# A change to a kernel

A Trainium2 kernel in Tile for eight cores. Each change is traced through the code before it is run; then its result is given, and at the end why.

## The inputs

From the reference program:

~~~python
D_MODEL = 1024
BATCH = 1
SEQ = 1024
DEPTH = 1
GRID_W = 64
CTX_LEN = 256
N_MIXERS = 4
EPS = 1e-6
N_MOD = 6
FNET_GROUPS = 4
FNET_GROUP_DIM = D_MODEL // FNET_GROUPS
NA_HEADS = 16
NA_HEAD_DIM = D_MODEL // NA_HEADS
NA_WIN_ROWS = 8
NA_WIN_COLS = 16
SG_CHUNK = 128
SG_GROUPS = 4
SG_DIM = D_MODEL
SG_GROUP_DIM = SG_DIM // SG_GROUPS
ATT_HEADS = 16
ATT_KV_HEADS = 4
ATT_GROUP = ATT_HEADS // ATT_KV_HEADS
ATT_HEAD_DIM = D_MODEL // ATT_HEADS
ATT_Q_BLOCK = 128
ROPE_THETA = 10000.0
FFN_DIM = 2816
FFN_CONV = 3
kernel_name = "hybrid_interleaved_diffusion_trunk"
_drawn_inputs = setup_float32
def setup_float32(seed: int = 0) -> dict:
    key = jax.random.key(0)
    ks = iter(jax.random.split(key, 32))
    D = D_MODEL
    inv = D ** -0.5
    n_a, n_b, n_c, n_d = (_layers_using(m) for m in range(N_MIXERS))
    qkv_dim = (ATT_HEADS + 2 * ATT_KV_HEADS) * ATT_HEAD_DIM
    return {
        "x": _normal(next(ks), (BATCH, SEQ, D), 1.0),
        "c": _normal(next(ks), (BATCH, D), 1.0),
        "ctx": _normal(next(ks), (BATCH, CTX_LEN, D), 1.0),
        "c_ctx": _normal(next(ks), (D,), 1.0),
        "w_mod": _normal(next(ks), (DEPTH, D, N_MOD * D), 0.5 * inv),
        "b_mod": _normal(next(ks), (DEPTH, N_MOD * D), 0.01),
        "g_norm_mix": 1.0 + _normal(next(ks), (DEPTH, D), 0.02),
        "g_norm_ffn": 1.0 + _normal(next(ks), (DEPTH, D), 0.02),
        "w_ffn_up": _normal(next(ks), (DEPTH, D, 2 * FFN_DIM), inv),
        "w_ffn_conv": _normal(next(ks), (DEPTH, FFN_CONV, FFN_DIM), FFN_CONV ** -0.5),
        "b_ffn_conv": _normal(next(ks), (DEPTH, FFN_DIM), 0.01),
        "w_ffn_down": _normal(next(ks), (DEPTH, FFN_DIM, D), FFN_DIM ** -0.5),
        "w_fnet_out": _normal(next(ks), (n_a, D, D), inv),
        "w_na_qkv": _normal(next(ks), (n_b, D, 3 * D), inv),
        "na_rel_bias": _normal(next(ks), (n_b, NA_HEADS, 2 * NA_WIN_ROWS - 1, 2 * NA_WIN_COLS - 1), 0.1),
        "w_na_out": _normal(next(ks), (n_b, D, D), inv),
        "w_sg_in": _normal(next(ks), (n_c, D, 2 * SG_DIM), inv),
        "g_sg_v": 1.0 + _normal(next(ks), (n_c, SG_DIM), 0.02),
        "w_sg_spatial": _normal(next(ks), (n_c, SG_GROUPS, SG_CHUNK, SG_CHUNK), SG_CHUNK ** -0.5),
        "b_sg_spatial": 1.0 + _normal(next(ks), (n_c, SG_GROUPS, SG_CHUNK), 0.01),
        "w_sg_out": _normal(next(ks), (n_c, SG_DIM, D), SG_DIM ** -0.5),
        "w_att_qkv": _normal(next(ks), (n_d, D, qkv_dim), inv),
        "g_att_q": 1.0 + _normal(next(ks), (n_d, ATT_HEAD_DIM), 0.02),
        "g_att_k": 1.0 + _normal(next(ks), (n_d, ATT_HEAD_DIM), 0.02),
        "w_att_out": _normal(next(ks), (n_d, ATT_HEADS * ATT_HEAD_DIM, D), (ATT_HEADS * ATT_HEAD_DIM) ** -0.5),
        "g_final": 1.0 + _normal(next(ks), (D,), 0.02),
    }
def setup_float32(seed=0):
    import zlib
    import numpy as np
    out = dict(_drawn_inputs(seed))
    spreads = {}
    factors = {'b_mod': 5.031, 'g_norm_mix': 8.0, 'g_norm_ffn': 8.0, 'b_ffn_conv': 47.9, 'g_final': 8.168}
    for name, (base, spread) in spreads.items():
        noise = np.random.default_rng([zlib.crc32(name.encode()), seed]).standard_normal(out[name].shape)
        drawn = base * np.exp(spread * noise) if base else spread * noise
        out[name] = jnp.asarray(drawn.astype(out[name].dtype))
    for name, factor in factors.items():
        out[name] = (out[name] * factor).astype(out[name].dtype)
    return out
def setup_inputs():
    return {k: jnp.asarray(v).astype(jnp.bfloat16) for k, v in setup_float32(0).items()}
~~~

## The kernel

This version passes the check below.

~~~python
import numpy as np
import ml_dtypes
from concourse import mybir
import concourse.bass as bass
BF = mybir.dt.bfloat16
F32 = mybir.dt.float32
ACT = mybir.ActivationFunctionType
ALU = mybir.AluOpType
ENG = mybir.EngineType
EPS = 1e-6
L = 1024
D = 1024
FF = 2816
FC = FF // 8
MT = (128, 128, 96)
def input_shard_spec():
    eight = ("core_a", "core_b", "hbm")
    return {
        "x": (None, None, eight),
        "g_norm_mix": (None, None),
        "w_ffn_conv": (None, None, eight),
        "b_ffn_conv": (None, eight),
        "w_ffn_down": (None, None, ("core_b", "hbm")),
        "g_final": (("core_b", "hbm"),),
    }
def _trig(l, k):
    th = 2 * np.pi * ((l[..., None].astype(np.int64) * k) % L) / L
    return np.cos(th) / 32.0, np.sin(th) / 32.0
def _seq_odd():
    p = np.arange(128)[:, None]
    l = np.concatenate([2 * p + q for q in range(2)], axis=1)
    c, s = _trig(l, 2 * np.arange(256) + 1)
    return np.concatenate([c, s], axis=2).astype(ml_dtypes.bfloat16)
def _seq_even():
    p = np.arange(128)[:, None]
    l = np.concatenate([2 * p + q for q in range(2)], axis=1)
    c0, s0 = _trig(l, 4 * np.arange(129))
    c2, s2 = _trig(l, 4 * np.arange(128) + 2)
    return np.concatenate([c0, s0, c2, s2], axis=2).astype(ml_dtypes.bfloat16)
def _chan_basis():
    ch = np.arange(128)[:, None]
    j = np.arange(256)[None, :]
    th = 2 * np.pi * ((ch * j) % 256) / 256
    m = np.stack([np.cos(th), -np.sin(th)], axis=1) / 16.0
    return np.ascontiguousarray(m).astype(ml_dtypes.bfloat16)
def _misc():
    p = np.arange(128)
    return np.eye(128).astype(ml_dtypes.bfloat16)
def kernel(tc, ins, outs):
    nc = tc.nc
    out = outs[0]
    so_d = nc.inline_tensor(_seq_odd(), name="seq_odd")
    se_d = nc.inline_tensor(_seq_even(), name="seq_even")
    chan_d = nc.inline_tensor(_chan_basis(), name="chan_basis")
    misc_d = nc.inline_tensor(_misc(), name="misc_const")
    hrd = nc.dram_tensor("hrd", [8, 64, 256], BF)
    rg = [list(range(8))]
    mm = nc.tensor.matmul
    V, S, G, SP = nc.vector, nc.scalar, nc.gpsimd, nc.sync
    with (
        tc.sbuf_pool(name="sb", bufs=1) as sb,
        tc.psum_pool(name="pa", bufs=6) as pa,
        tc.psum_pool(name="pb", bufs=2) as pbk,
        tc.manual_schedule(),
    ):
        def bank(name, dt=F32):
            return pa.tile([128, 512 if dt == F32 else 1024], dt, name=name, tag="a")
        def ybank(name, dt=F32):
            return pbk.tile([128, 512 if dt == F32 else 1024], dt, name=name, tag="b")
        def tile(shape, dt, name):
            return sb.tile(shape, dt, name=name)
        def after(insts, *deps):
            for inst in insts if isinstance(insts, list) else [insts]:
                for d in deps:
                    tc.add_manual_dep(
                        inst.ins, d.ins.name,
                        mybir.DependencyInfo(mybir.DependencyClass.Sync, mybir.DependencyReason.DATA),
                        reason="pace")
            return insts
        xs = sb.tile([128, 8, 128], BF, name="xs", tag="x8")
        cv = tile([128, 8], BF, "cv")
        sodd = tile([128, 2, 512], BF, "sodd")
        seven = tile([128, 2, 514], BF, "seven")
        chanb = tile([128, 2, 2, 256], BF, "chanb")
        ident = tile([128, 128], BF, "ident")
        wma = tile([128, 8, 256], BF, "wma")
        wmb = tile([128, 8, 384], BF, "wmb")
        wmc = tile([128, 8, 128], BF, "wmc")
        vecs = tile([64, 128], BF, "vecs")
        wout = sb.tile([128, 4, 8, 256], BF, name="wout", tag="w16")
        wu = tile([128, 8, 2, FC], BF, "wu")
        wd = tile([128, 22, 256], BF, "wd")
        cvw = tile([4, FC], BF, "cvw")
        gfb = tile([128, 256], BF, "gfb")
        ssum = tile([128, 8], F32, "ssum")
        ssall = tile([128, 8, 8], F32, "ssall")
        mao = tile([128, 2], F32, "mao")
        maa = tile([128, 8, 2], F32, "maa")
        mbo = [tile([128, 3], F32, "mbo"), tile([128, 1], F32, "mco")]
        mba = [tile([128, 8, 3], F32, "mba"), tile([128, 8, 1], F32, "mca")]
        xr = tile([128, 8, 128], BF, "xr")
        pq = tile([128, 2, 1024], BF, "pq")
        pqr = tile([128, 8, 2, 128], BF, "pqr")
        hd = tile([128, 8, 128], BF, "hd")
        aT = tile([128, 4, 8, 2, 128], BF, "aT")
        hrow = tile([64, 2, 1024], BF, "hrow")
        hres = tile([128, 4, 256], BF, "hres")
        gt2d = tile([16, 2, 1024], BF, "gt2d")
        gt2q = tile([128, 256], BF, "gt2q")
        mTa = [tile([128, 8, 4, 128], BF, f"mTa{m}") for m in range(2)]
        mTb = tile([128, 4, 6, 128], BF, "mTb")
        fins = [tile([128, 1, 8, 129], F32, f"fin{c}") for c in range(3)] + [tile([128, 2, 8, 65], F32, "fin3")]
        xin = ins["x"][0].rearrange("(b p q) c -> p b q c", b=4, q=2)
        wmr = ins["w_mod"][0].rearrange("(p k) c -> p k c", k=8)
        pidg = G.partition_id()
        for h in range(2):
            SP.dma_start(out=xs[:, 4 * h:4 * h + 4], in_=xin[:, 2 * h:2 * h + 2])
        SP.dma_start(out=ident[:], in_=misc_d[:, :])
        SP.dma_start(out=cv[:], in_=ins["c"][0].rearrange("(p k) -> p k", k=8))
        SP.dma_start(out=vecs[56:64], in_=ins["g_norm_ffn"][0].rearrange("(n p) -> n p", p=128))
        wma_src = wmr[:, :, bass.ds(pidg * 256, 256)]
        for h in range(2):
            G.dma_start(out=wma[:, 4 * h:4 * h + 4], in_=wma_src[:, 4 * h:4 * h + 4])
        pid = SP.partition_id()
        sgn = tile([128, 2, 256], BF, "sgn")
        ones = tile([128, 128], BF, "ones")
        gpad = tile([128, 3, 1026], BF, "gpad")
        tmp = tile([128, 1], F32, "tmp")
        V.memset(ones[:], 1.0)
        V.memset(tmp[:], 0.0)
        epsc = tile([128, 1], F32, "epsc")
        V.memset(epsc[:], EPS)
        V.memset(gpad[:, :, 0:1026:1025], 0.0)
        def warm(n):
            w = ybank("warm")
            for _ in range(n):
                mm(w[:, 0:128], ones[:], ones[:], start=True, stop=True)
        shared = [ssall[:], maa[:], mba[0][:], mba[1][:], xr[:], pqr[:], aT[:], hrd[:, :, :], gt2q[:]]
        shared += [mTa[0][:], mTa[1][:], mTb[:]] + [f[:] for f in fins]
        with tc.collective(replica_groups=rg, shared_outs=shared, sems=28) as cc:
            sems = iter(cc.sems)
            def bcast(dst, src, acquire, **kw):
                s = next(sems)
                inc = cc.remote_dma_broadcast_einops(dst, src, remote_sem=s, **kw)
                cc.wait_inc(s, inc, acquire=[acquire])
            S.activation(tmp[:], tmp[:], ACT.Silu)
            S.dma_start(out=vecs[0:48], in_=ins["b_mod"][0].rearrange("(n p) -> n p", p=128))
            S.dma_start(out=vecs[48:56], in_=ins["g_norm_mix"][0].rearrange("(n p) -> n p", p=128))
            warm(24)
            cs = tile([128, 8], BF, "cs")
            junk = tile([128, 128], BF, "junk")
            junk2 = tile([128, 128], BF, "junk2")
            pidv = V.partition_id()
            st = {}
            for k in (0, 1, 4, 5):
                st[k] = V.scalar_tensor_tensor(
                    junk2[:], xs[:, k], 1.0 / D, xs[:, k], ALU.mult, ALU.mult, accum_out=ssum[:, k:k + 1])
            for k in (2, 3, 6, 7):
                st[k] = S.activation(junk[:], xs[:, k], ACT.Square, scale=D ** -0.5, accum_out=ssum[:, k:k + 1])
            S.activation(cs[:], cv[:], ACT.Silu)
            S.activation(tmp[:], epsc[:], ACT.Sqrt)
            after(SP.dma_start(out=sodd[:], in_=so_d[:, :, :]), st[5])
            SP.dma_start(out=seven[:], in_=se_d[:, :, :])
            SP.dma_start(out=chanb[:, 0], in_=chan_d[:, :, :])
            bcast(ssall[:], ssum[:], ssall[:], repeat="R p f -> S p R f")
            bcast(xr[:], xs[:], xr[:], rearrange="R p S c -> S p R c")
            warm(25)
            map_ = bank("map")
            for j in range(2):
                for k in range(8):
                    mm(map_[:, j:j + 1], wma[:, k, 128 * j:128 * (j + 1)], cs[:, k:k + 1],
                       start=(k == 0), stop=(k == 7))
            vps_ = bank("vecp", BF)
            nc.tensor.transpose(vps_[:, 0:64], vecs[:], ident[0:64, 0:64])
            sstot = tile([128, 8], F32, "sstot")
            V.tensor_reduce(sstot[:], ssall[:].rearrange("p r k -> p k r"), mybir.AxisListType.X, ALU.add)
            rs1 = tile([128, 8], F32, "rs1")
            S.activation(rs1[:], sstot[:], ACT.Sqrt, bias=epsc[:])
            rsi = V.reciprocal(rs1[:], rs1[:])
            maoi = S.activation(mao[:], map_[:, 0:2], ACT.Copy)
            vcol = tile([128, 64], F32, "vcol")
            S.activation(vcol[:], vps_[:, 0:64], ACT.Copy)
            bcast(maa[:], mao[:], maa[:], repeat="R p f -> S p R f")
            def load_wmb():
                return SP.dma_start(out=wmb[:], in_=wmr[:, :, bass.ds(pid * 384 + 2048, 384)])
            def load_wmc():
                return SP.dma_start(out=wmc[:], in_=wmr[:, :, bass.ds(pid * 128 + 5120, 128)])
            wor = ins["w_fnet_out"][0].rearrange("(k p) (b c) -> p b k c", p=128, b=4)
            wur = ins["w_ffn_up"][0].rearrange("(k p) c -> p k c", p=128)
            def load_wout(b, h):
                return SP.dma_start(out=wout[:, b, 4 * h:4 * h + 4], in_=wor[:, b, 4 * h:4 * h + 4])
            def load_wu(k):
                return [
                    SP.dma_start(out=wu[:, k:k + 2, h], in_=wur[:, k:k + 2, bass.ds(pid * FC + FF * h, FC)])
                    for h in range(2)
                ]
            load_wout(0, 0)
            load_wmb()
            dpre = tile([128, 4], F32, "dpre")
            G.tensor_scalar(dpre[:, 0:1], vcol[:, bass.ds(pidg + 8, 1)], 1.0, None, ALU.add)
            G.tensor_copy(dpre[:, 1:2], vcol[:, bass.ds(pidg + 48, 1)])
            G.tensor_scalar(dpre[:, 2:3], vcol[:, bass.ds(pidg + 48, 1)], -1.0, None, ALU.mult)
            G.tensor_copy(dpre[:, 3:4], vcol[:, bass.ds(pidg, 1)])
            xn = tile([128, 8, 128], BF, "xn")
            for q in range(4, 6):
                S.activation(xn[:, q], xs[:, q], ACT.Copy, scale=rs1[:, q:q + 1])
            V.tensor_tensor(
                xn[:, 0:4], xs[:, 0:4], rs1[:, 0:4].unsqueeze(2).to_broadcast([128, 4, 128]), ALU.mult)
            for q in range(6, 8):
                V.tensor_scalar(xn[:, q], xs[:, q], rs1[:, q:q + 1], None, ALU.mult)
            G.memset(sgn[:, :, 0:256:2], 1.0)
            G.memset(sgn[:, :, 1:256:2], -1.0)
            G.tensor_tensor(chanb[:, 1], chanb[:, 0], sgn[:], ALU.mult)
            xo = tile([128, 4, 128], BF, "xo")
            xe = tile([128, 4, 128], BF, "xe")
            xee = tile([128, 2, 128], BF, "xee")
            xeo = tile([128, 2, 128], BF, "xeo")
            xoi = V.tensor_tensor(xo[:], xn[:, 0:4], xn[:, 4:8], ALU.subtract)
            V.tensor_tensor(xe[:], xn[:, 0:4], xn[:, 4:8], ALU.add)
            V.tensor_tensor(xee[:], xe[:, 0:2], xe[:, 2:4], ALU.add)
            V.tensor_tensor(xeo[:], xe[:, 0:2], xe[:, 2:4], ALU.subtract)
            po_c, po_s, pe_c, pe_s = bank("po_c"), bank("po_s"), bank("pe_c"), bank("pe_s")
            nxo = tile([128, 2, 128], BF, "nxo")
            S.activation(nxo[:], xo[:, 2:4], ACT.Copy, scale=-1.0)
            def odd0(dst, c0):
                for q in range(2):
                    mm(dst[:, 0:256], xo[:, q], sodd[:, q, c0:c0 + 256], start=(q == 0), stop=False)
            def odd1(dst, c1, r, other, stop):
                for q in range(2):
                    mm(dst[:, r:256:2], other[:, q], sodd[:, q, c1 + r:c1 + 256:2], start=False,
                       stop=(stop and q == 1))
            odd0(po_c, 0)
            odd0(po_s, 256)
            odd1(po_s, 0, 0, xo[:, 2:4], False)
            odd1(po_c, 256, 1, xo[:, 2:4], False)
            odd1(po_c, 256, 0, nxo, True)
            odd1(po_s, 0, 1, nxo, True)
            dcol = tile([128, 3], F32, "dcol")
            maf = maa[:].rearrange("p r j -> p (r j)")
            for i in range(2):
                V.scalar_tensor_tensor(
                    dcol[:, i:i + 1], maf[:, bass.ds(pidv + 8, 1)], dpre[:, 0:1], dpre[:, i + 1:i + 2], ALU.add, ALU.mult)
            V.tensor_scalar(dcol[:, 2:3], maf[:, bass.ds(pidv, 1)], dpre[:, 3:4], 32.0, ALU.add, ALU.mult)
            for dst, src, a, b in (
                (pe_c[:, 0:257:2], xee, 0, 129), (pe_c[:, 1:257:2], xeo, 258, 386),
                (pe_s[:, 0:257:2], xee, 129, 258), (pe_s[:, 1:257:2], xeo, 386, 514),
            ):
                for q in range(2):
                    mm(dst, src[:, q], seven[:, q, a:b], start=(q == 0), stop=(q == 1))
            dp, dn = dcol[:, 0:1], dcol[:, 1:2]
            P, Q = pq[:, 0], pq[:, 1]
            Pv = P.rearrange("c (b q p) -> c q b p", b=4, q=2)
            Qv = Q.rearrange("c (b q p) -> c q b p", b=4, q=2)
            def two(ap):
                return ap.rearrange("c (b p) -> c b p", b=2)
            def rev(ps, hi):
                return two(ps[:, hi:hi - 256:-1] if hi >= 256 else ps[:, hi::-1])
            S.activation(Pv[:, 1, 0:2], two(po_c[:, 0:256]), ACT.Copy, scale=dp)
            S.activation(Pv[:, 1, 2:4], rev(po_c, 255), ACT.Copy, scale=dp)
            S.activation(Pv[:, 0, 0:2], two(pe_c[:, 0:256]), ACT.Copy, scale=dp)
            S.activation(Pv[:, 0, 2:4], rev(pe_c, 256), ACT.Copy, scale=dp)
            ev1 = S.activation(P[:, 0:1], pe_c[:, 0:1], ACT.Identity, scale=dp, bias=dcol[:, 2:3])
            V.tensor_scalar(Qv[:, 1, 0:2], two(po_s[:, 0:256]), dp, None, ALU.mult)
            V.tensor_scalar(Qv[:, 1, 2:4], rev(po_s, 255), dn, None, ALU.mult)
            V.tensor_scalar(Qv[:, 0, 0:2], two(pe_s[:, 0:256]), dp, None, ALU.mult)
            ev2 = V.tensor_scalar(Qv[:, 0, 2:4], rev(pe_s, 256), dn, None, ALU.mult)
            bcast(pqr[:], pq[:].rearrange("p q (s t) -> p q s t", s=8), pqr[:], rearrange="R p q S t -> S p R q t")
            after(load_wout(0, 1), ev1, ev2)
            load_wout(1, 0)
            def mods(i):
                w, nj = ((wmb, 3), (wmc, 1))[i]
                mbp = ybank("mbp")
                for j in range(nj):
                    for k in range(8):
                        mm(mbp[:, j:j + 1], w[:, k, 128 * j:128 * (j + 1)], cs[:, k:k + 1],
                           start=(k == 0), stop=(k == 7))
                mi = S.activation(mbo[i][:], mbp[:, 0:nj], ACT.Copy)
                bcast(mba[i][:], mbo[i][:], mba[i][:], repeat="R p f -> S p R f")
                return mi
            def mod_cols(i, c0, n):
                mB = tile([128, n], F32, f"mB{i}")
                V.tensor_tensor(mB[:], mba[i][:].rearrange("p r j -> p (r j)"), vcol[:, c0:c0 + n], ALU.add)
                return mB
            warm(20)
            mi = mods(0)
            after(load_wout(1, 1), mi)
            for b in range(2, 4):
                for h in range(2):
                    load_wout(b, h)
            SP.dma_start(out=cvw[0:3], in_=ins["w_ffn_conv"][0])
            SP.dma_start(out=cvw[3:4], in_=ins["b_ffn_conv"][:, :])
            for k in (0, 2, 4):
                load_wu(k)
            load_wmc()
            xtp = bank("xtp", BF)
            for k in range(8):
                nc.tensor.transpose(xtp[:, 128 * k:128 * (k + 1)], xr[:, k], ident[:])
            xT = tile([128, 1024], BF, "xT")
            V.tensor_copy(xT[:], xtp[:])
            warm(3)
            fT = tile([128, 8, 128], BF, "fT")
            for h in range(4):
                fp = bank("fp")
                for jj in range(2):
                    j = 2 * h + jj
                    n = 0
                    for i in range(2):
                        for s in range(2):
                            mm(fp[:, 128 * jj:128 * (jj + 1)], chanb[:, i, s, 128 * jj:128 * (jj + 1)],
                               pqr[:, 2 * h + i, s], start=(n == 0), stop=(n == 3))
                            n += 1
                fo = fT[:, 2 * h:2 * h + 2].rearrange("p a b -> p (a b)")
                if h % 2 == 0:
                    S.activation(fo, fp[:, 0:256], ACT.Copy)
                else:
                    V.tensor_copy(fo, fp[:, 0:256])
            mA = mod_cols(0, 16, 24)
            d2 = tile([128, 8], F32, "d2")
            V.scalar_tensor_tensor(d2[:], mA[:, 16:24], 1.0, vcol[:, 56:64], ALU.add, ALU.mult)
            hT = tile([128, 8, 128], BF, "hT")
            hsq = tile([128, 8, 128], BF, "hsq")
            kb = {(w, m, hh): None for (w, m) in ((0, 0), (0, 1), (0, 2)) for hh in range(2)}
            aTv = aT[:].rearrange("c g (b q) o p -> c g o b p q", q=2)
            def up(ps, w, m, n, k, hh):
                mm(ps[0:n, :], wu[:, k, w, 128 * m:128 * m + n],
                   aTv[:, k // 2, k % 2, 2 * hh:2 * hh + 2], start=(k == 0), stop=(k == 7))
            def kstep(k):
                for (w, m, hh) in kb:
                    if kb[w, m, hh] is None:
                        kb[w, m, hh] = bank("kb")
                    up(kb[w, m, hh], w, m, MT[m], k, hh)
            hD = tile([128, 8, 128], BF, "hD")
            hn = tile([128, 8, 128], BF, "hn")
            rsc = tile([128, 1], BF, "rsc")
            std2 = tile([128, 1], F32, "std2")
            gt2w = sb.tile([128, 8, 128], BF, name="gt2w", tag="x8")
            cw = tile([128, 3, 4], F32, "cw")
            hTs = []
            for o in range(8):
                yp = ybank("yp")
                for j in range(8):
                    mm(yp[:, 0:128], wout[:, o // 2, j, 128 * (o % 2):128 * (o % 2) + 128], fT[:, j],
                       start=(j == 0), stop=(j == 7))
                hTs.append(
                    V.scalar_tensor_tensor(hT[:, o], yp[:, 0:128], mA[:, o:o + 1], xT[:, 128 * o:128 * (o + 1)], ALU.mult, ALU.add))
                S.activation(hsq[:, o], hT[:, o], ACT.Square, scale=D ** -0.5)
                V.tensor_scalar(hD[:, o], hT[:, o], d2[:, o:o + 1], None, ALU.mult)
            warm(8)
            msp = bank("msp")
            for o in range(8):
                mm(msp[:, 0:1], hsq[:, o], ones[:, 0:1], start=(o == 0), stop=(o == 7))
            S.activation(std2[:], msp[:, 0:1], ACT.Sqrt, bias=epsc[:])
            with nc.allow_low_precision(reason="one bf16 factor per token"):
                V.reciprocal(rsc[:], std2[:])
            warm(9)
            rsb = ybank("rsb")
            mm(rsb[:, 0:128], rsc[:].to_broadcast([128, 128]), ident[:], start=True, stop=True)
            for o0, n in ((0, 1), (1, 1), (2, 2), (4, 2), (6, 2)):
                s2 = slice(o0, o0 + n)
                V.tensor_tensor(
                    hn[:, s2], hD[:, s2], rsb[:, 0:128].unsqueeze(1).to_broadcast([128, n, 128]), ALU.mult)
                if n == 1:
                    hd_ = V.tensor_scalar(hd[:, o0], hn[:, o0], mA[:, 8 + o0:9 + o0], None, ALU.add)
                else:
                    hd_ = V.tensor_tensor(
                        hd[:, s2], hn[:, s2], mA[:, 8 + o0:8 + o0 + n].unsqueeze(2).to_broadcast([128, n, 128]),
                        ALU.add)
                dst = aT[:, o0 // 2, :, o0 % 2:o0 % 2 + n]
                bcast(dst, hd[:, s2], dst, repeat="R p o t -> S p R o t")
            after(load_wu(6), hd_)
            wdr = ins["w_ffn_down"][0].rearrange("(r x) f -> x r f", r=8)
            wdl = [SP.dma_start(out=wd[:, 8 * m:8 * m + 8], in_=wdr[128 * m:128 * (m + 1)]) for m in range(2)]
            for r in range(8):
                SP.dma_start(
                    out=wd[16 * r:16 * (r + 1), 16:22],
                    in_=wdr[256:352, r].rearrange("(i s) f -> s i f", s=16))
            SP.dma_start(out=gfb[:], in_=ins["g_final"][:].unsqueeze(0).to_broadcast([128, 256]))
            for j in range(2):
                htp = bank("htp", BF)
                for o in range(8):
                    nc.tensor.transpose(htp[0:64, 128 * o:128 * (o + 1)], hT[:, o, j::2], ident[:])
                S.activation(hrow[:, j], htp[0:64], ACT.Copy)
            def aux(k):
                if k == 0:
                    after(wdl, mods(1))
                    S.activation(tmp[:], tmp[:], ACT.Silu)
                    mC = mod_cols(1, 40, 8)
                    G.tensor_tensor(
                        gt2w[:], ident[:].unsqueeze(1).to_broadcast([128, 8, 128]),
                        mC[:].unsqueeze(2).to_broadcast([128, 8, 128]), ALU.mult)
                if k == 4:
                    for h in range(2):
                        gp = ybank("gp")
                        mm(gp[:], ones[:], gt2w[:, 4 * h:4 * h + 4].rearrange("p a b -> p (a b)"),
                           start=True, stop=True)
                        S.activation(
                            gt2d[:, :, 512 * h:512 * (h + 1)], gp[0:16].unsqueeze(1).to_broadcast([16, 2, 512]), ACT.Copy)
                    bcast(gt2q[:], gt2d[:].rearrange("p j (u f) -> p (j u) f", u=4), gt2q[:],
                          rearrange="R t S f -> S (R t) f")
                    bcast(hrd[:, :, :], hrow[:].rearrange("p j (u f) -> p (j u) f", u=4), hrd[:, :, :],
                          rearrange="R k S f -> S R k f")
                    for r in range(8):
                        h, b, q = r // 4, r // 2 % 2, r % 2
                        SP.dma_start(
                            out=hres[64 * q + 32 * b:64 * q + 32 * b + 32, 2 * h:2 * h + 2],
                            in_=hrd[r].rearrange("(t e) f -> t e f", e=2))
                if k == 3:
                    cp = ybank("cp")
                    for m, n in enumerate(MT):
                        mm(cp[0:n, 4 * m:4 * m + 4], cvw[:, 128 * m:128 * m + n], ident[0:4, 0:4],
                           start=True, stop=True)
                    V.tensor_copy(cw[:, 0:2].rearrange("p m j -> p (m j)"), cp[:, 0:8])
                    V.tensor_copy(cw[0:96, 2], cp[0:96, 8:12])
            warm(5)
            for k in range(8):
                kstep(k)
                aux(k)
            def wd_scale(eng, a, b):
                eng.tensor_tensor(
                    wd[:, a:b], wd[:, a:b], gt2q[:].unsqueeze(1).to_broadcast([128, b - a, 256]), ALU.mult)
            wd_scale(V, 0, 8)
            wd_scale(G, 8, 16)
            wd_scale(G, 16, 22)
            mTd = sb.tile([128, 2, 8, 4, 128], BF, name="mTd", tag="w16")
            mTe = tile([96, 8, 4, 128], BF, "mTe")
            mds = [mTd[:, 0], mTd[:, 1], mTe[:]]
            sgs = {}
            def g_evict(m, n, ps):
                for hh in range(2):
                    S.activation(gpad[0:n, m, 1 + 512 * hh:513 + 512 * hh], ps[hh][0:n, :], ACT.Copy)
            cs3 = {}
            hs = [slice(512 * h, 512 * (h + 1)) for h in range(2)]
            def conv_scale(m, h):
                n = MT[m]
                c = [sb.tile([128, 512], BF, name=f"c{j}", tag=f"c{j}", bufs=3) for j in range(3)]
                cs3[m, h] = c
                o = 512 * h
                S.activation(c[2][0:n], gpad[0:n, m, o + 2:o + 514], ACT.Copy, scale=cw[0:n, m, 2:3])
                V.tensor_scalar(c[0][0:n], gpad[0:n, m, o:o + 512], cw[0:n, m, 0:1], None, ALU.mult)
                V.tensor_scalar(c[1][0:n], gpad[0:n, m, o + 1:o + 513], cw[0:n, m, 1:2], None, ALU.mult)
            def conv_add(m, h):
                n = MT[m]
                c = cs3[m, h]
                V.tensor_tensor(c[1][0:n], c[0][0:n], c[1][0:n], ALU.add)
                V.tensor_tensor(c[2][0:n], c[2][0:n], c[1][0:n], ALU.add)
            def silu(m, h):
                n = MT[m]
                sgs[m, h] = sb.tile([128, 512], BF, name="sg", tag="sg", bufs=6)
                S.activation(sgs[m, h][0:n], cs3[m, h][2][0:n], ACT.Silu, bias=cw[0:n, m, 3:4])
            def gate(m, h, ps):
                n = MT[m]
                def v(ap):
                    return ap.rearrange("p (k g q) -> p g q k", g=4, q=2)
                V.tensor_tensor(
                    mds[m][:, 4 * h:4 * h + 4, 0].rearrange("p g (q k) -> p g q k", q=2),
                    v(ps[0:n, :]), v(sgs[m, h][0:n]), ALU.mult)
            def dup(m, a, b):
                n = MT[m]
                V.tensor_copy(
                    mds[m][:, a:b, 1:4], mds[m][:, a:b, 0:1].to_broadcast([n, b - a, 3, 128]))
            def up_inner(m, h, bk):
                ps = bk("ui")
                for k in range(8):
                    up(ps, 1, m, MT[m], k, h)
                return ps
            def ship(m, h):
                dup(m, 4 * h, 4 * h + 4)
                dst = mTa[m][:, :, 2 * h:2 * h + 2]
                bcast(dst, mds[m].rearrange("p (c j) u t -> p c (j u) t", j=2)[:, 2 * h:2 * h + 2], dst,
                      rearrange="R p c S t -> S p R c t")
            def ship2(c):
                dup(2, 2 * c, 2 * c + 2)
                bcast(mTb[:, c], mTe[:, 2 * c:2 * c + 2].rearrange("p j u t -> p (j u) t"), mTb[:, c],
                      rearrange="R (i s) S t -> S (R s) i t", sizes={"s": 16})
            yps = {}
            def cols(c, a):
                n = 256 if c < 3 else 128
                return n, slice(n * a, n * (a + 1))
            def down01(c, a, bk):
                n, f = cols(c, a)
                yps[c, a] = bk("yps")
                for m in range(2):
                    for r in range(8):
                        mm(yps[c, a][:, 0:n], mTa[m][:, r, c], wd[:, 8 * m + r, f], start=(m == 0 and r == 0), stop=False)
            def down2(c, a):
                n, f = cols(c, a)
                for i in range(6):
                    mm(yps[c, a][:, 0:n], mTb[:, c, i], wd[:, 16 + i, f], start=False, stop=(i == 5))
            junk3 = tile([128, 256], BF, "junk3")
            def emit(c):
                w = 1 if c < 3 else 2
                n = 256 // w
                for a in range(w):
                    f = slice(n * a, n * (a + 1))
                    zt = tile([128, n // 2 + 1], F32, f"zt{c}{a}")
                    z = tile([128, n], BF, f"z{c}{a}")
                    V.tensor_tensor(z[:], yps[c, a][:, 0:n], hres[:, c, f], ALU.add)
                    V.tensor_tensor(zt[:, 0:n // 2].bitcast(BF), z[:], gfb[:, f], ALU.mult)
                    S.activation(
                        junk3[:, 0:n], z[:], ACT.Square, scale=D ** -0.5, accum_out=zt[:, n // 2:n // 2 + 1])
                    bcast(fins[c][:, a], zt[:], fins[c][:, a], repeat="R p f -> S p R f")
            outr = out[0].rearrange("(h k e j q) f -> h e q k j f", h=2, e=2, j=2, q=2)
            def finish(c):
                w = 1 if c < 3 else 2
                n = 256 // w
                ss = tile([128, 2], F32, f"ss{c}")
                V.tensor_reduce(
                    ss[:], fins[c][:, :, :, n // 2].rearrange("p a (j u) -> p j a u", j=2), mybir.AxisListType.XY, ALU.add)
                S.activation(ss[:], ss[:], ACT.Sqrt, bias=epsc[:])
                V.reciprocal(ss[:], ss[:])
                ot = sb.tile([128, 2, 1024], BF, name="ot", tag="ot", bufs=3)
                o = outr[c // 2, c % 2]
                for j in range(2):
                    V.tensor_scalar(
                        ot[:, j].rearrange("p (u w f) -> p w u f", u=4, w=w),
                        fins[c][:, :, 4 * j:4 * j + 4, 0:n // 2].bitcast(BF),
                        ss[:, j:j + 1], None, ALU.mult)
                    if c == 3:
                        for q, e in enumerate((SP, G)):
                            e.dma_start(out=o[q, :, j], in_=ot[64 * q:64 * (q + 1), j])
                if c < 3:
                    for q in range(2):
                        SP.dma_start(out=o[q], in_=ot[64 * q:64 * (q + 1)])
            g_evict(0, 128, [kb[0, 0, 0], kb[0, 0, 1]])
            conv_scale(0, 0)
            g_evict(1, 128, [kb[0, 1, 0], kb[0, 1, 1]])
            conv_add(0, 0)
            conv_scale(1, 0)
            silu(0, 0)
            conv_add(1, 0)
            g_evict(2, 96, [kb[0, 2, 0], kb[0, 2, 1]])
            vs = {}
            vs[0, 0] = up_inner(0, 0, ybank)
            gate(0, 0, vs[0, 0])
            ship(0, 0)
            conv_scale(2, 0)
            silu(1, 0)
            conv_add(2, 0)
            vs[1, 0] = up_inner(1, 0, ybank)
            gate(1, 0, vs[1, 0])
            ship(1, 0)
            silu(2, 0)
            vs[2, 0] = up_inner(2, 0, bank)
            gate(2, 0, vs[2, 0])
            ship2(0)
            ship2(1)
            vs[0, 1] = up_inner(0, 1, bank)
            for m in range(2):
                conv_scale(m, 1)
                conv_add(m, 1)
                silu(m, 1)
            down01(0, 0, bank)
            down2(0, 0)
            vs[1, 1] = up_inner(1, 1, bank)
            emit(0)
            conv_scale(2, 1)
            conv_add(2, 1)
            silu(2, 1)
            S.activation(tmp[:], epsc[:], ACT.Sqrt)
            for m in range(2):
                gate(m, 1, vs[m, 1])
                ship(m, 1)
            vs[2, 1] = up_inner(2, 1, bank)
            gate(2, 1, vs[2, 1])
            ship2(2)
            ship2(3)
            down01(1, 0, ybank)
            down2(1, 0)
            finish(0)
            emit(1)
            down01(2, 0, bank)
            down2(2, 0)
            emit(2)
            finish(1)
            for a in range(2):
                down01(3, a, bank)
                down2(3, a)
            emit(3)
            finish(2)
            finish(3)
~~~

## The check

Each version is built for the chip and then run in the instruction-level simulator with its race detector on. The run must end, and the outputs must be finite and agree with the reference within bounds. A version can fail by a data race, a semaphore race, a deadlock, NaN or inf, wrong values, a read of memory that it has not written, or a refusal by the build. The simulator fills memory that was never written with NaN and refuses most reads of bytes that still belong to an earlier tile. Tile gives a tile its slot at its first write; tiles of one tag take their slots in the order in which the code first writes them, while other ready work may be reordered; a deadlock over slots is found when the kernel is built.

## Change 1, to the kernel above

~~~diff
--- before.py
+++ after.py
@@ -105,7 +105,7 @@
         aT = tile([128, 4, 8, 2, 128], BF, "aT")
         hrow = tile([64, 2, 1024], BF, "hrow")
         hres = tile([128, 4, 256], BF, "hres")
-        gt2d = tile([16, 2, 1024], BF, "gt2d")
+        gt2s = tile([128, 2, 128], BF, "gt2s")
         gt2q = tile([128, 256], BF, "gt2q")
         mTa = [tile([128, 8, 4, 128], BF, f"mTa{m}") for m in range(2)]
         mTb = tile([128, 4, 6, 128], BF, "mTb")
@@ -146,6 +146,8 @@
             S.activation(tmp[:], tmp[:], ACT.Silu)
             S.dma_start(out=vecs[0:48], in_=ins["b_mod"][0].rearrange("(n p) -> n p", p=128))
             S.dma_start(out=vecs[48:56], in_=ins["g_norm_mix"][0].rearrange("(n p) -> n p", p=128))
+            S.dma_start(out=cvw[0:3], in_=ins["w_ffn_conv"][0])
+            S.dma_start(out=cvw[3:4], in_=ins["b_ffn_conv"][:, :])
             warm(24)
             cs = tile([128, 8], BF, "cs")
             junk = tile([128, 128], BF, "junk")
@@ -189,12 +191,14 @@
             wur = ins["w_ffn_up"][0].rearrange("(k p) c -> p k c", p=128)
             def load_wout(b, h):
                 return SP.dma_start(out=wout[:, b, 4 * h:4 * h + 4], in_=wor[:, b, 4 * h:4 * h + 4])
+            def load_wout2(b, j):
+                return SP.dma_start(out=wout[:, b, j:j + 2], in_=wor[:, b, j:j + 2])
             def load_wu(k):
                 return [
                     SP.dma_start(out=wu[:, k:k + 2, h], in_=wur[:, k:k + 2, bass.ds(pid * FC + FF * h, FC)])
                     for h in range(2)
                 ]
-            load_wout(0, 0)
+            after(load_wout(0, 0), maoi)
             load_wmb()
             dpre = tile([128, 4], F32, "dpre")
             G.tensor_scalar(dpre[:, 0:1], vcol[:, bass.ds(pidg + 8, 1)], 1.0, None, ALU.add)
@@ -265,8 +269,16 @@
             V.tensor_scalar(Qv[:, 0, 0:2], two(pe_s[:, 0:256]), dp, None, ALU.mult)
             ev2 = V.tensor_scalar(Qv[:, 0, 2:4], rev(pe_s, 256), dn, None, ALU.mult)
             bcast(pqr[:], pq[:].rearrange("p q (s t) -> p q s t", s=8), pqr[:], rearrange="R p q S t -> S p R q t")
-            after(load_wout(0, 1), ev1, ev2)
+            load_wout2(0, 4)
+            after(load_wout2(0, 6), ev1, ev2)
             load_wout(1, 0)
+            cw = tile([128, 3, 4], F32, "cw")
+            cp = bank("cp")
+            for m, n in enumerate(MT):
+                mm(cp[0:n, 4 * m:4 * m + 4], cvw[:, 128 * m:128 * m + n], ident[0:4, 0:4],
+                   start=True, stop=True)
+            V.tensor_copy(cw[:, 0:2].rearrange("p m j -> p (m j)"), cp[:, 0:8])
+            V.tensor_copy(cw[0:96, 2], cp[0:96, 8:12])
             def mods(i):
                 w, nj = ((wmb, 3), (wmc, 1))[i]
                 mbp = ybank("mbp")
@@ -277,18 +289,16 @@
                 mi = S.activation(mbo[i][:], mbp[:, 0:nj], ACT.Copy)
                 bcast(mba[i][:], mbo[i][:], mba[i][:], repeat="R p f -> S p R f")
                 return mi
-            def mod_cols(i, c0, n):
-                mB = tile([128, n], F32, f"mB{i}")
+            def mod_cols(i, c0, n, dt=F32):
+                mB = tile([128, n], dt, f"mB{i}")
                 V.tensor_tensor(mB[:], mba[i][:].rearrange("p r j -> p (r j)"), vcol[:, c0:c0 + n], ALU.add)
                 return mB
-            warm(20)
+            warm(16)
             mi = mods(0)
             after(load_wout(1, 1), mi)
             for b in range(2, 4):
                 for h in range(2):
                     load_wout(b, h)
-            SP.dma_start(out=cvw[0:3], in_=ins["w_ffn_conv"][0])
-            SP.dma_start(out=cvw[3:4], in_=ins["b_ffn_conv"][:, :])
             for k in (0, 2, 4):
                 load_wu(k)
             load_wmc()
@@ -333,18 +343,24 @@
             hn = tile([128, 8, 128], BF, "hn")
             rsc = tile([128, 1], BF, "rsc")
             std2 = tile([128, 1], F32, "std2")
-            gt2w = sb.tile([128, 8, 128], BF, name="gt2w", tag="x8")
-            cw = tile([128, 3, 4], F32, "cw")
             hTs = []
-            for o in range(8):
-                yp = ybank("yp")
-                for j in range(8):
+            def ymm(yp, o, a, b):
+                for j in range(a, b):
                     mm(yp[:, 0:128], wout[:, o // 2, j, 128 * (o % 2):128 * (o % 2) + 128], fT[:, j],
                        start=(j == 0), stop=(j == 7))
-                hTs.append(
-                    V.scalar_tensor_tensor(hT[:, o], yp[:, 0:128], mA[:, o:o + 1], xT[:, 128 * o:128 * (o + 1)], ALU.mult, ALU.add))
-                S.activation(hsq[:, o], hT[:, o], ACT.Square, scale=D ** -0.5)
-                V.tensor_scalar(hD[:, o], hT[:, o], d2[:, o:o + 1], None, ALU.mult)
+            for o0, cutj in ((0, 6), (2, 8), (4, 8), (6, 4)):
+                yps2 = [ybank("yp") for _ in range(2)]
+                if cutj < 8:
+                    for i in range(2):
+                        ymm(yps2[i], o0 + i, 0, cutj)
+                for i in range(2):
+                    o, yp = o0 + i, yps2[i]
+                    ymm(yp, o, cutj % 8, 8)
+                    hTs.append(
+                        V.scalar_tensor_tensor(
+                            hT[:, o], yp[:, 0:128], mA[:, o:o + 1], xT[:, 128 * o:128 * (o + 1)], ALU.mult, ALU.add))
+                    S.activation(hsq[:, o], hT[:, o], ACT.Square, scale=D ** -0.5)
+                    V.tensor_scalar(hD[:, o], hT[:, o], d2[:, o:o + 1], None, ALU.mult)
             warm(8)
             msp = bank("msp")
             for o in range(8):
@@ -384,19 +400,16 @@
                 if k == 0:
                     after(wdl, mods(1))
                     S.activation(tmp[:], tmp[:], ACT.Silu)
-                    mC = mod_cols(1, 40, 8)
-                    G.tensor_tensor(
-                        gt2w[:], ident[:].unsqueeze(1).to_broadcast([128, 8, 128]),
-                        mC[:].unsqueeze(2).to_broadcast([128, 8, 128]), ALU.mult)
-                if k == 4:
-                    for h in range(2):
-                        gp = ybank("gp")
-                        mm(gp[:], ones[:], gt2w[:, 4 * h:4 * h + 4].rearrange("p a b -> p (a b)"),
+                    aux.mC = mod_cols(1, 40, 8, BF)
+                if k == 3:
+                    gp = ybank("gp")
+                    mv = aux.mC[:].rearrange("p (u n) -> p n u", n=2)
+                    for n in range(2):
+                        mm(gp[:, 128 * n:128 * (n + 1)], mv[:, n].unsqueeze(1).to_broadcast([128, 32, 4]), ident[:],
                            start=True, stop=True)
-                        S.activation(
-                            gt2d[:, :, 512 * h:512 * (h + 1)], gp[0:16].unsqueeze(1).to_broadcast([16, 2, 512]), ACT.Copy)
-                    bcast(gt2q[:], gt2d[:].rearrange("p j (u f) -> p (j u) f", u=4), gt2q[:],
-                          rearrange="R t S f -> S (R t) f")
+                    S.activation(gt2s[:].rearrange("p n f -> p (n f)"), gp[:, 0:256], ACT.Copy)
+                    bcast(gt2q[:], gt2s[:].rearrange("p n f -> p (n f)"), gt2q[:],
+                          rearrange="R (t S) f -> S (R t) f", sizes={"t": 16})
                     bcast(hrd[:, :, :], hrow[:].rearrange("p j (u f) -> p (j u) f", u=4), hrd[:, :, :],
                           rearrange="R k S f -> S R k f")
                     for r in range(8):
@@ -404,13 +417,6 @@
                         SP.dma_start(
                             out=hres[64 * q + 32 * b:64 * q + 32 * b + 32, 2 * h:2 * h + 2],
                             in_=hrd[r].rearrange("(t e) f -> t e f", e=2))
-                if k == 3:
-                    cp = ybank("cp")
-                    for m, n in enumerate(MT):
-                        mm(cp[0:n, 4 * m:4 * m + 4], cvw[:, 128 * m:128 * m + n], ident[0:4, 0:4],
-                           start=True, stop=True)
-                    V.tensor_copy(cw[:, 0:2].rearrange("p m j -> p (m j)"), cp[:, 0:8])
-                    V.tensor_copy(cw[0:96, 2], cp[0:96, 8:12])
             warm(5)
             for k in range(8):
                 kstep(k)
~~~

### Trace

**Step 1. The hunks in order.**
- h1: `gt2d` [16,2,1024] becomes `gt2s` [128,2,128], bf16, own tag.
- h2: the two `cvw` loads now issue from `S`, after the `vecs` loads.
- h3: `load_wout2(b, j)` loads two k-rows; `load_wout(0, 0)` gains a dependency on `maoi`.
- h4: `load_wout(0, 1)` is split into `load_wout2(0, 4)` and `load_wout2(0, 6)`; the `cp` matmuls and `cw` copies move here, with `cp` in tag "a" instead of "b".
- h5: `mod_cols` gains `dt`; `warm(20)` becomes `warm(16)`; the old `cvw` loads go.
- h6: `gt2w` goes; the `yp` loop works on pairs with split contractions.
- h7: `aux(0)` stores `aux.mC` in bf16; the gate-row matmuls move from k=4 to k=3 with a new stationary operand; the `gt2q` broadcast uses a new pattern.
- h8: the old `cp` block at k=3 goes.

**Step 2. Space and names.** `gt2d` took 4096 bytes per partition and `gt2s` takes 512. `gt2w` shared tag "x8" with `xs`, both 2048 bytes, so that tag keeps its size with one user. `mB1` shrinks. SBUF use falls. In the printed code no line still reads `gt2d` or `gt2w`. `maoi` is assigned at `maoi = S.activation(mao[:], ...)`, above its new use. `cw` is created before `conv_scale` and `silu` use it. `aux.mC` is a function attribute set at k=0 and read at k=3.

**Step 3. `cvw` from the ACT queue.** Who writes `cvw` before the matmul? `S.dma_start(out=cvw[0:3], ...)` and `S.dma_start(out=cvw[3:4], ...)`, two disjoint partition ranges, both traced before `mm(cp[...], cvw[...])`. Tile derives the read-after-write waits from those accesses. These are plain DMAs, and the Trainium skill's DMA page lists ACT as an HWDGE issuer. All four partitions are written before the K=4 contraction.

**Step 4. `after(load_wout(0, 0), maoi)`: can SP wait for ever?** `maoi` needs the `map` matmuls. Those need `wma` (from `G`) and `cs`, which `S` makes from `cv`. `cv` is an SP load issued far earlier. The `st[5]` wait on the `sodd` load needs only `xs`, also earlier on SP. Nothing that `maoi` needs sits behind this load on SP. There is no cycle.

**Step 5. Split `wout` loads.** `load_wout2(0, 4)` fills j 4:6, `load_wout2(0, 6)` fills 6:8, and `load_wout(0, 0)` fills 0:4. Block b=0 is complete. `ev1` and `ev2` hold only the last of these, and they depend on the compute chain, not on `wout`. `wout` is the first tile of tag "w16", so an early write meets no earlier owner.

**Step 6. `cp` in tag "a".** First writes in this tag run: map, vecp, po_c, po_s, pe_c, pe_s (six slots), then cp as the seventh. It takes a slot freed by an earlier tile; `map` is read by `maoi` and `vecp` by the `vcol` copy, both issued earlier. Next come xtp (8), fp ×4 (9–12), msp (13), htp ×2 (14, 15), then kb ×6 (16–21).

Could the six `kb` banks wait on a tile freed only after `kstep`? All of cp, xtp, fp, msp and htp have their readers traced before `kstep(0)`. The readers of `cp` are the two `V.tensor_copy` lines right after it; they follow `ev2` on V, which waits only for `pe_s` and `dcol`. Slots move on.

The `cp` data: m=0 writes columns 0:4 and m=1 writes 4:8 on 128 partitions; m=2 writes 8:12 on 96. The copies read `cp[:, 0:8]` and `cp[0:96, 8:12]`, exactly the written part. Every matmul has `start=True`; by the Trainium skill's PSUM page this clears bits, not data, and nothing accumulates here.

**Step 7. The `yp` pairs, by hand.** First trip, o0=0, cutj=6: `ymm(yps2[0], 0, 0, 6)` opens o=0 with start at j=0; `ymm(yps2[1], 1, 0, 6)` opens o=1 in the other slot. Then `ymm(yp, 0, 6, 8)` ends with stop at j=7, and o=1 likewise. Does the second start clear the first group's bits? The zero region is one bank, and each `ybank` tile is a whole bank, so the two groups are apart.

Middle trip, o0=2, cutj=8: the early block is skipped, and `cutj % 8` is 0, so j runs 0 to 8. Last trip, o0=6, cutj=4: 0:4 for both, then 4:8. No j is lost or doubled.

Slots: the pair at o0=6 needs yp4 and yp5 released. Their only reader is `V.scalar_tensor_tensor`, traced in the trip before, whose inputs `mA` and `xT` do not depend on yp6. Two slots suffice, since each pair needs exactly two.

**Step 8. The new gate rows.** `mC` is [128,8] bf16. `mv` is "p (u n) -> p n u" with n=2, so `mv[:, n][k, u]` is `mC[k, 2u+n]`. Broadcast to [128,32,4], the stationary column is m = 4a+u. With `ident` moving, out[m, f] = `mC[f, 2u+n]`, u = m % 4. So `gp[m, 128n+f]` holds gate column 256u+128n+f.

For m=0 that is columns 0:256, for m=5 columns 256:512, for m=127 columns 768:1024. Both halves are written before the copy of `gp[:, 0:256]`. Each is a single matmul, so the second `start=True` harms nothing. Both operands are bf16, K=128, M=128, N=128. Zero-step stationaries already appear in `rsc[:].to_broadcast([128, 128])`; here there are two free dims with steps 0 and 2. The Trainium skill describes engine operands as 4-D step/count patterns, which this fits; the builder's own shape check is not printed.

**Step 9. The `gt2q` scatter.** Old: receiver S got chunk S % 4, since S = 4j+u, into partitions 16R+t. New: "R (t S) f -> S (R t) f" with t=16 makes source partition 8t+S. Partition 8t+S holds chunk (8t+S) % 4 = S % 4, the same. S=0 reads 0, 8, ..., 120; S=5 reads 5, 13, ..., 125, chunk 1; S=7 reads 7, ..., 127, chunk 3.

Sixteen rows from each of eight senders fill all 128 rows of `gt2q`, identical values throughout. The source steps eight rows in dim 0, and the DMA rule cited by the skill concerns non-leading dims that step partitions, so this form does not fall under it.

**Step 10. Precision and order.** Earlier, `mC` was F32 and rounded to bf16 in `gt2w`; now it rounds in `mC`. Multiplying by an identity is exact, so the values match. The bf16 output is an elementwise add, not an accumulation.

PE at k=3 waits for `mC`, hence for `mba[1]` from all cores. Each core sends it at k=0, before its own k=3, so no core blocks another. `after(wdl, mods(1))` is unchanged, and `load_wmc` precedes it on SP.

**Step 11. Semaphores and tag "b".** The `bcast` calls number the same: 2, 1, 1, 1, 5, 1, 2, 4, 4, 5, in all 26 of 28. In tag "b" during `kstep`, the order is warm, mbp, gp; `gp` is read by the `gt2s` copy before `up_inner` takes a slot. `hrow` is written before its broadcast, now one k earlier beside `gt2q`.

**Step 12. Weighing.** No fault was found. The riskiest new access is the partition-strided source of the `gt2q` broadcast, closed by `to_broadcast([128, 32, 4])`, which puts chunk p % 4 on partition p. What remains open is whether the builder accepts the two-dim stationary and S inside the partition group. The forecast is that the version passes, with a refusal by the build as the main alternative.

Verdict before the run: it passes the check (chance of passing: 84 in 100).

### Result

The version was refused by the build.

~~~text
AssertionError: matmul: the stationary operand (lhsT) lowers to [[8, 128], [0, 32], [2, 4]], which must be a [K, M] pattern with exactly one free dimension (got 3 dims including the partition dim); slice or rearrange lhsT so its free dims merge (the compiler back end: "RHS AP can only have one free dimension")
~~~

## Trying a fix

The message refuses the stationary operand of the gate-row matmul in `aux(3)`. Its `[8, 128]` is the partition dim of `mB1`, eight elements per row. `[0, 32]` is the broadcast from `unsqueeze(1).to_broadcast([128, 32, 4])`, and `[2, 4]` is u in `mv[:, n]`, since "p (u n) -> p n u" leaves u a step of 2. Column m = 4a+u reads element 2u+n, so its offset returns to n after every four columns. No single step does that, and the two free dims cannot merge. `rsc[:].to_broadcast([128, 128])` passes because it has only one free dim. A repair can supply the same 128 columns from memory, with one free step. Repeating them with one copy behind `mod_cols` keeps the two matmuls and the `gt2q` scatter as the change laid them out.

~~~diff
--- before.py
+++ after.py
@@ -401,10 +401,13 @@
                     after(wdl, mods(1))
                     S.activation(tmp[:], tmp[:], ACT.Silu)
-                    aux.mC = mod_cols(1, 40, 8, BF)
+                    mC = mod_cols(1, 40, 8, BF)
+                    aux.gw = tile([128, 2, 128], BF, "gtw")
+                    V.tensor_copy(
+                        aux.gw[:].rearrange("p n (a u) -> p n a u", u=4),
+                        mC[:].rearrange("p (u n) -> p n u", n=2).unsqueeze(2).to_broadcast([128, 2, 32, 4]))
                 if k == 3:
                     gp = ybank("gp")
-                    mv = aux.mC[:].rearrange("p (u n) -> p n u", n=2)
                     for n in range(2):
-                        mm(gp[:, 128 * n:128 * (n + 1)], mv[:, n].unsqueeze(1).to_broadcast([128, 32, 4]), ident[:],
+                        mm(gp[:, 128 * n:128 * (n + 1)], aux.gw[:, n], ident[:],
                            start=True, stop=True)
                     S.activation(gt2s[:].rearrange("p n f -> p (n f)"), gp[:, 0:256], ACT.Copy)
~~~

Each `aux.gw[:, n]` lowers to 128 partitions and one free dim of step 1 and count 128, with element 4a+u equal to `mC[k, 2u+n]`. The copy has three free dims, as `dup` has, and adds 512 bytes per partition where `gt2d` freed more. It follows `mod_cols` on V, so it brings no new cycle. The refusal may have hidden a fault in the `gt2q` broadcast, whose S sits inside the source's partition group; that is the main remaining risk. Chance of passing: 77 in 100.

The patched version passed the check.

The run confirms that the builder takes `aux.gw[:, n]` as a stationary operand. It also bears out the `gt2q` source with S inside its partition group, which the forecast held as the main risk. The patched version was not run on a chip. The patch cures the fault. It gives up the copy-free stationary view, at the price of one V copy and 512 bytes per partition. The change's other hunks were not tested alone.

## Why change 1 failed

The deciding rule comes from the message: `lhsT` must be a [K, M] pattern with exactly one free dimension. The Trainium skill's SBUF page describes engine operands as 4-D step/count patterns. The message is stricter for this operand, and it governs here. Before the change the gate-row stationary was `ones[:]`, with one free dimension, and the gate values came in through the moving operand `gt2w`.

On a chip. The build refuses this version, so no program exists and nothing reaches a chip.

The trace in hindsight. Step 8 went wrong. It worked out the right two free dimensions, "with steps 0 and 2", then rested on the 4-D operand pattern and on `rsc[:].to_broadcast([128, 128])`. That precedent supports a zero step and not a second dimension. It was assumed that the general limit for engine operands also covers the stationary one.

The printed matmuls gave a warning. The other `lhsT` operands, such as `wma[:, k, 128 * j:128 * (j + 1)]`, `hsq[:, o]` and `mTa[m][:, r, c]`, have one free dimension, while a multi-dimensional view such as `aTv` in `up` appears as the moving operand.

Step 12 named this refusal as the main alternative, yet called the `gt2q` source the riskiest access. The patched version kept that source and passed. The chunk map of step 9 and the 26 `bcast` calls of step 11 hold.

To carry over. When a change passes a broadcast or strided view as `lhsT`, write out its step/count list and check that the free dimensions merge into one: with nonzero steps, the outer step must equal the inner count times the inner step. A one-dimensional zero-step precedent does not cover a two-dimensional view.
